# Earlier loading and transposing of the spatial weights in the opening phase, with new PSUM banks for them and for the last input tile, and a reordered gating step on the Vector engine

A Trainium2 kernel in raw Bass, reviewed for correctness before it was run.

## The reference

~~~python
import math
import jax, jax.numpy as jnp
from jax import lax
import numpy as np
D_MODEL = 1024
BATCH = 1
SEQ = 512
DEPTH = 2
CONV_CH = D_MODEL // 2
CONV_WIDTH = 31
SGU_CH = D_MODEL // 2
SGU_GROUPS = 8
SGU_GROUP_CH = SGU_CH // SGU_GROUPS
SGU_CHUNK = 128
EVEN_IN = 2 * CONV_CH + 2 * SGU_CH
ATTN_GROUPS = ((128, 1), (512, 4), (2048, 16))
N_ATTN_GROUPS = len(ATTN_GROUPS)
HEADS_PER_GROUP = 8
HEAD_DIM = 128
ATTN_WIDTH = HEADS_PER_GROUP * HEAD_DIM
ODD_IN = N_ATTN_GROUPS * 3 * ATTN_WIDTH
ATTN_BLOCK = 128
ROT_DIM = HEAD_DIM // 4
ROPE_THETA = 500000.0
FFN_HIDDEN = ((-(-8 * D_MODEL // 3) + 255) // 256) * 256
N_EVEN = (DEPTH + 1) // 2
N_ODD = DEPTH // 2
DN_ALPHA = (2.0 * DEPTH) ** 0.25
DN_BETA = (8.0 * DEPTH) ** -0.25
LN_EPS = 1e-5
kernel_name = 'hybrid_conv_sgu_dilated_attn_deepnorm'
def layer_norm(x, g, b):
    xf = x.astype(jnp.float32)
    mu = jnp.mean(xf, axis=-1, keepdims=True)
    xc = xf - mu
    var = jnp.mean(xc * xc, axis=-1, keepdims=True)
    y = xc * lax.rsqrt(var + LN_EPS)
    return (y * g.astype(jnp.float32) + b.astype(jnp.float32)).astype(x.dtype)
def partial_rope(t, positions):
    half = ROT_DIM // 2
    inv_freq = ROPE_THETA ** (-jnp.arange(0, ROT_DIM, 2, dtype=jnp.float32) / ROT_DIM)
    ang = positions.astype(jnp.float32)[..., None] * inv_freq
    cos = jnp.cos(ang)[:, :, None, :]
    sin = jnp.sin(ang)[:, :, None, :]
    tf = t.astype(jnp.float32)
    r1, r2, rest = tf[..., :half], tf[..., half:ROT_DIM], tf[..., ROT_DIM:]
    out = jnp.concatenate([r1 * cos - r2 * sin, r2 * cos + r1 * sin, rest], axis=-1)
    return out.astype(t.dtype)
def dilated_window_attention(q, k, v, dilation, steps):
    B, S, H, Dh = q.shape
    Q = ATTN_BLOCK
    L = -(-S // dilation)
    L = -(-L // Q) * Q
    nb = L // Q
    S_pad = L * dilation
    pad = ((0, 0), (0, S_pad - S), (0, 0), (0, 0))
    def to_streams(t):
        t = jnp.pad(t, pad).reshape(B, L, dilation, H, Dh)
        return t.transpose(0, 2, 3, 1, 4).reshape(B, dilation, H, nb, Q, Dh)
    def with_prev(t):
        prev = jnp.pad(t, ((0, 0), (0, 0), (0, 0), (1, 0), (0, 0), (0, 0)))[:, :, :, :-1]
        return jnp.concatenate([prev, t], axis=4)
    qs = to_streams(q)
    kb = with_prev(to_streams(k))
    vb = with_prev(to_streams(v))
    s = jnp.einsum('brhnqd,brhnkd->brhnqk', qs, kb,
                   preferred_element_type=jnp.float32) * (Dh ** -0.5)
    qi = jnp.arange(Q)[:, None]
    kj = jnp.arange(2 * Q)[None, :]
    dist = Q + qi - kj
    band = (dist >= 0) & (dist <= steps)
    has_prev = (jnp.arange(nb)[:, None, None] > 0) | (kj[None] >= Q)
    valid = band[None] & has_prev
    s = jnp.where(valid, s, -jnp.inf)
    m = jnp.max(s, axis=-1, keepdims=True)
    p = jnp.exp(s - m)
    denom = jnp.sum(p, axis=-1, keepdims=True)
    o = jnp.einsum('brhnqk,brhnkd->brhnqd', p, vb.astype(jnp.float32)) / denom
    lse = (m + jnp.log(denom))[..., 0]
    o = o.reshape(B, dilation, H, L, Dh).transpose(0, 3, 1, 2, 4).reshape(B, S_pad, H, Dh)[:, :S]
    lse = lse.reshape(B, dilation, H, L).transpose(0, 3, 1, 2).reshape(B, S_pad, H)[:, :S]
    return o, lse
def conv_sgu_mixer(x, w_in, conv_w, conv_b, conv_ln_g, conv_ln_b,
                   sgu_ln_g, sgu_ln_b, w_spatial, b_spatial, w_out):
    B, S, _ = x.shape
    h = x @ w_in
    a_val = h[..., :CONV_CH]
    a_gate = h[..., CONV_CH:2 * CONV_CH]
    z = h[..., 2 * CONV_CH:]
    a = a_val * jax.nn.sigmoid(a_gate)
    a = lax.conv_general_dilated(a, conv_w[:, None, :].astype(a.dtype), window_strides=(1,),
                                 padding=[(CONV_WIDTH - 1, 0)],
                                 dimension_numbers=('NWC', 'WIO', 'NWC'),
                                 feature_group_count=CONV_CH) + conv_b
    a = jax.nn.silu(layer_norm(a, conv_ln_g, conv_ln_b))
    z = jax.nn.gelu(z, approximate=False)
    u, v = z[..., :SGU_CH], z[..., SGU_CH:]
    v = layer_norm(v, sgu_ln_g, sgu_ln_b).reshape(B, S // SGU_CHUNK, SGU_CHUNK, SGU_GROUPS, SGU_GROUP_CH)
    causal = jnp.tril(jnp.ones((SGU_CHUNK, SGU_CHUNK), dtype=w_spatial.dtype))
    sv = jnp.einsum('hts,bnshc->bnthc', w_spatial * causal, v) + b_spatial.T[None, None, :, :, None]
    g = u * sv.reshape(B, S, SGU_CH)
    return jnp.concatenate([a, g], axis=-1) @ w_out
def dilated_attention_mixer(x, positions, w_qkv, w_out):
    B, S, _ = x.shape
    qkv = (x @ w_qkv).reshape(B, S, N_ATTN_GROUPS, 3, HEADS_PER_GROUP, HEAD_DIM)
    outs, lses = [], []
    for gi, (window, dilation) in enumerate(ATTN_GROUPS):
        q = partial_rope(qkv[:, :, gi, 0], positions)
        k = partial_rope(qkv[:, :, gi, 1], positions)
        v = qkv[:, :, gi, 2]
        o, lse = dilated_window_attention(q, k, v, dilation, window // dilation)
        outs.append(o)
        lses.append(lse)
    wts = jax.nn.softmax(jnp.stack(lses, axis=0), axis=0)
    o = jnp.sum(wts[..., None] * jnp.stack(outs, axis=0), axis=0)
    return o.reshape(B, S, ATTN_WIDTH).astype(x.dtype) @ w_out
def swiglu(x, w_gate, w_up, w_down):
    return (jax.nn.silu(x @ w_gate) * (x @ w_up)) @ w_down
def setup_inputs(seed: int = 0) -> dict:
    key = jax.random.key(seed)
    ks = jax.random.split(key, 20)
    f32 = jnp.float32
    def nrm(k, shape, scale):
        return jax.random.normal(k, shape, f32) * scale
    x = jax.random.normal(ks[0], (BATCH, SEQ, D_MODEL), f32)
    positions = jnp.broadcast_to(jnp.arange(SEQ, dtype=jnp.int32), (BATCH, SEQ))
    ev_w_in = nrm(ks[1], (N_EVEN, D_MODEL, EVEN_IN), D_MODEL ** -0.5)
    ev_conv_w = nrm(ks[2], (N_EVEN, CONV_WIDTH, CONV_CH), CONV_WIDTH ** -0.5)
    ev_conv_b = nrm(ks[3], (N_EVEN, CONV_CH), 0.02)
    ev_conv_ln_g = 1.0 + nrm(ks[4], (N_EVEN, CONV_CH), 0.05)
    ev_conv_ln_b = nrm(ks[5], (N_EVEN, CONV_CH), 0.02)
    ev_sgu_ln_g = 1.0 + nrm(ks[6], (N_EVEN, SGU_CH), 0.05)
    ev_sgu_ln_b = nrm(ks[7], (N_EVEN, SGU_CH), 0.02)
    ev_w_spatial = nrm(ks[8], (N_EVEN, SGU_GROUPS, SGU_CHUNK, SGU_CHUNK), SGU_CHUNK ** -0.5)
    ev_b_spatial = 1.0 + nrm(ks[9], (N_EVEN, SGU_GROUPS, SGU_CHUNK), 0.1)
    ev_w_out = nrm(ks[10], (N_EVEN, CONV_CH + SGU_CH, D_MODEL), DN_BETA * (CONV_CH + SGU_CH) ** -0.5)
    od_w_qkv = nrm(ks[11], (N_ODD, D_MODEL, ODD_IN), D_MODEL ** -0.5)
    od_w_out = nrm(ks[12], (N_ODD, ATTN_WIDTH, D_MODEL), DN_BETA * ATTN_WIDTH ** -0.5)
    ffn_w_gate = nrm(ks[13], (DEPTH, D_MODEL, FFN_HIDDEN), D_MODEL ** -0.5)
    ffn_w_up = nrm(ks[14], (DEPTH, D_MODEL, FFN_HIDDEN), D_MODEL ** -0.5)
    ffn_w_down = nrm(ks[15], (DEPTH, FFN_HIDDEN, D_MODEL), DN_BETA * FFN_HIDDEN ** -0.5)
    ln_g = 1.0 + nrm(ks[16], (DEPTH, 2, D_MODEL), 0.05)
    ln_b = nrm(ks[17], (DEPTH, 2, D_MODEL), 0.02)
    return {'x': x, 'positions': positions,
            'ev_w_in': ev_w_in, 'ev_conv_w': ev_conv_w, 'ev_conv_b': ev_conv_b,
            'ev_conv_ln_g': ev_conv_ln_g, 'ev_conv_ln_b': ev_conv_ln_b,
            'ev_sgu_ln_g': ev_sgu_ln_g, 'ev_sgu_ln_b': ev_sgu_ln_b,
            'ev_w_spatial': ev_w_spatial, 'ev_b_spatial': ev_b_spatial, 'ev_w_out': ev_w_out,
            'od_w_qkv': od_w_qkv, 'od_w_out': od_w_out,
            'ffn_w_gate': ffn_w_gate, 'ffn_w_up': ffn_w_up, 'ffn_w_down': ffn_w_down,
            'ln_g': ln_g, 'ln_b': ln_b}
def reference(x, positions, ev_w_in, ev_conv_w, ev_conv_b, ev_conv_ln_g, ev_conv_ln_b,
              ev_sgu_ln_g, ev_sgu_ln_b, ev_w_spatial, ev_b_spatial, ev_w_out,
              od_w_qkv, od_w_out, ffn_w_gate, ffn_w_up, ffn_w_down, ln_g, ln_b):
    for layer in range(DEPTH):
        i = layer // 2
        if layer % 2 == 0:
            h = conv_sgu_mixer(x, ev_w_in[i], ev_conv_w[i], ev_conv_b[i], ev_conv_ln_g[i], ev_conv_ln_b[i],
                               ev_sgu_ln_g[i], ev_sgu_ln_b[i], ev_w_spatial[i], ev_b_spatial[i], ev_w_out[i])
        else:
            h = dilated_attention_mixer(x, positions, od_w_qkv[i], od_w_out[i])
        x = layer_norm(DN_ALPHA * x + h, ln_g[layer, 0], ln_b[layer, 0])
        x = layer_norm(DN_ALPHA * x + swiglu(x, ffn_w_gate[layer], ffn_w_up[layer], ffn_w_down[layer]),
                       ln_g[layer, 1], ln_b[layer, 1])
    return x
_drawn_inputs = setup_inputs
def setup_inputs(seed=0):
    import zlib
    import numpy as np
    out = dict(_drawn_inputs(seed))
    spreads = {}
    factors = {'ev_conv_b': 8.0,
     'ev_conv_ln_g': 6.241,
     'ev_conv_ln_b': 25.919,
     'ev_sgu_ln_g': 8.0,
     'ev_sgu_ln_b': 43.976,
     'ev_b_spatial': 3.469}
    for name, (base, spread) in spreads.items():
        noise = np.random.default_rng([zlib.crc32(name.encode()), seed]).standard_normal(out[name].shape)
        drawn = base * np.exp(spread * noise) if base else spread * noise
        out[name] = __import__('jax').numpy.asarray(drawn.astype(out[name].dtype))
    for name, factor in factors.items():
        out[name] = (out[name] * factor).astype(out[name].dtype)
    return out
~~~

## The kernel before

This version passed the check below.

Parts that the change does not touch are left out, as marked.

~~~python
from contextlib import ExitStack
import numpy as np
import concourse.bass as bass
from concourse import mybir
F32 = mybir.dt.float32
F32R = mybir.dt.float32r
I32 = mybir.dt.int32
ACT = mybir.ActivationFunctionType
ALU = mybir.AluOpType
AXX = mybir.AxisListType.X
P = 128
D_MODEL = 1024
SEQ = 512
TILES = SEQ // P
KD = D_MODEL // P
CONV_CH = D_MODEL // 2
CONV_WIDTH = 31
PAD = CONV_WIDTH - 1
CC = CONV_CH // P
SGU_GROUPS = 8
GROUP_CH = CONV_CH // SGU_GROUPS
HEADS = 8
DH = 128
ROT = DH // 4
ROPE_THETA = 500000.0
NG = 3
DIL = 4
FFN = 2816
KF = FFN // P
ALPHA = 4.0 ** 0.25
EPS = 1e-5
SCALE = float(DH) ** -0.5
MASKED = -3.0e38
SHIFT_TILES = TILES - 1
SCALED_PARTS = 5
SLAB = 1024
RING = 4
N_IN, N_OUT, N_UP, N_DOWN, N_ATT = 16, 8, 2 * KF, KF, 72
S_IN = 0
# ... lines 40 to 42 left out
S_ATT = S_DOWN0 + N_DOWN
# ... lines 44 to 46 left out
N_SLABS = S_DOWN1 + N_DOWN
QUAD = 4
TURNS = HEADS // QUAD
QK_SLABS = QUAD * NG * 2
V_SLABS = NG * 4
TURN_SLABS = QK_SLABS + V_SLABS
BLOCKS_A = 2 * TILES - 1
BLOCKS = BLOCKS_A + 2 * TILES
PLAIN_TILES = 2
UNITS = KF - PLAIN_TILES
HALF = SEQ // 2
WARM_PRODUCTS = 10
KH = KD // 2
HT_FIRST = 3
HT_RING = 9
C_FAR, C_NEAR, C_UT, C_FREQ, C_SIGN = 0, 256, 640, 768, 769
N_CONST = 770
CONST_ROOM = 816
MT = P // DIL
TWO_PI = 2.0 * np.pi
BIG = 2048.0
PI_A = (6.25, 17.0 / 512.0)
# ... lines 69 to 73 left out
ROUND_MAGIC = 1.5 * 2.0 ** 23
PI_SAFE = 3.1415925
def constant_table():
    c = np.zeros((P, N_CONST), np.float32)
    row, col = np.arange(P)[:, None], np.arange(P)[None, :]
    own = np.where(row >= col, 0.0, MASKED)
# ... lines 80 to 84 left out
    c[:, C_NEAR:C_NEAR + 384] = np.concatenate([near_own, near_prev, near_own], 1)
    c[:, C_UT:C_UT + P] = col >= row
    half = ROT // 2
    freq = (ROPE_THETA ** (-np.arange(0, ROT, 2, dtype=np.float64) / ROT)).astype(np.float32)
    c[:, C_FREQ] = np.tile(freq, P // half)
    c[:, C_SIGN] = np.tile(np.concatenate([np.ones(half), -np.ones(half)]), P // ROT)
    return c
def trunk(nc, x, positions, ev_w_in, ev_conv_w, ev_conv_b, ev_conv_ln_g, ev_conv_ln_b, ev_sgu_ln_g,
          ev_sgu_ln_b, ev_w_spatial, ev_b_spatial, ev_w_out, od_w_qkv, od_w_out, ffn_w_gate, ffn_w_up,
          ffn_w_down, ln_g, ln_b, ident_in, const_in, out):
    ctx = ExitStack()
    with ctx:
        def sb(name, shape, dt=F32, scope=ctx):
            return scope.enter_context(nc.sbuf_tensor(name, shape, dt))
        def sem(name):
            return ctx.enter_context(nc.semaphore(name))
# ... lines 101 to 106 left out
        w_lo = [sb(f"w_lo{j}", [P, SLAB], F32R) for j in range(RING)]
        ident = sb("ident", [P, P])
        ones = sb("ones", [P, P])
        cos_t = sb("cos_t", [ROT, SEQ])
        sin_t = sb("sin_t", [ROT, SEQ])
        cst = sb("cst", [P, CONST_ROOM])
        norm_g = sb("norm_g", [P, D_MODEL])
        norm_b = sb("norm_b", [P, D_MODEL])
# ... lines 115 to 123 left out
        pq = ctx.enter_context(nc.psum_tensor("pq", [P, 8, 512], F32))
        ps = [pq[:, j, :] for j in (1, 2, 5, 6, 0, 3, 4, 7)]
        with ExitStack() as s:
            mix_hi = sb("mix_hi", [P, KD, SEQ], F32R, s)
# ... lines 128 to 131 left out
            v_tok = sb("v_tok", [P, TILES, CONV_CH], F32, s)
            wsp_raw = sb("wsp_raw", [P, SGU_GROUPS, P], F32, s)
            wsp_t = sb("wsp_t", [P, SGU_GROUPS, P], F32, s)
            b_sp = sb("b_sp", [P, CC, P], F32, s)
            sig = sb("sig", [P, 2, SEQ], F32, s)
# ... lines 137 to 163 left out
        with ExitStack() as s:
# ... lines 165 to 184 left out
            v_rows = nc.dram_tensor("v_rows", (TURNS, SEQ, QUAD * DH), F32, kind="Internal").ap()
            far_rows = nc.dram_tensor("far_rows", (TURNS, SEQ * 2 * QUAD), F32, kind="Internal").ap()
            fac_rows = nc.dram_tensor("fac_rows", (TURNS, SEQ * QUAD), F32, kind="Internal").ap()
# ... lines 188 to 193 left out
        rot_loaded = sem("rot_loaded")
        wsp_loaded = sem("wsp_loaded")
        par_loaded = sem("par_loaded")
        sgu_loaded = sem("sgu_loaded")
        ln_loaded = [sem(f"ln_loaded{e}") for e in range(4)]
        cst_loaded = sem("cst_loaded")
        out_stored = sem("out_stored")
        ones_set = sem("ones_set")
# ... lines 202 to 204 left out
        par_set = sem("par_set")
        wsp_turned = sem("wsp_turned")
        wsp_set = sem("wsp_set")
        xt_turned = sem("xt_turned")
        xt_hi_set = sem("xt_hi_set")
        xt_set = sem("xt_set")
        sig_set = sem("sig_set")
        a_set = sem("a_set")
# ... lines 213 to 317 left out
        CONV_B, CONV_G, CONV_O, SGU_G, SGU_B = (CC * CONV_WIDTH + n * CC for n in range(5))
        def halves(a):
            return a.rearrange("p (a n) -> p a n", a=2)
        def plain(slab):
            return slab - sum(min(max(slab - up - RING, 0), N_UP - RING) for up in (S_UP0, S_UP1))
        def unit_stage(up, par):
            first = (up + 2 * par) % RING
            return stage[:, first, :], stage[:, first + 1, :], stage[:, first:first + 2, :].rearrange(
                "p a (b n) -> p (a b) n", n=512)
        def unit_loaded(up, u, par):
            return 16 * ((up + RING + 2 * par) // RING + 1) + 8 * (u - par)
        def unit_banks(par):
            return (pq[:, 5, :], pq[:, 4, :], pq[:, 6, :]) if par else (pq[:, 1, :], pq[:, 0, :], pq[:, 2, :])
        def half_chunks(a):
            return a.rearrange("p (k n) -> p k n", n=P)
        def tile_banks(i):
            return pq[:, 2 * i:2 * i + 2, :]
        def by_stream(a):
            return a.rearrange("p (r m) -> p r m", r=DIL)
        def x_columns(e, t, half, i):
            chunks = t[:, 4 * half:4 * half + 4, :]
            if e == 2:
                return chunks.rearrange("p c (r m) -> p c r m", r=DIL)[:, :, :, i * MT:(i + 1) * MT]
            return chunks[:, :, i * P:(i + 1) * P]
        def x_turned(e, bank):
            if e == 2:
                return bank.rearrange("p (c m r) -> p c r m", r=DIL, m=MT)
            return bank.rearrange("p (c n) -> p c n", n=P)
        def turn_bank(e, i, half):
            return ps[i + 2 + 2 * half] if e == 2 and i >= 2 else pq[:, 2 * i + half, :]
        def conv_taps(slab):
            start = sum(count for s, count in after_slab.items() if s < slab)
            return [(n, *pool_taps[n]) for n in range(start, start + after_slab.get(slab, 0))]
        def qk_slab(s, c=0):
            h, g = divmod(s, NG)
            return S_ATT + h // QUAD * TURN_SLABS + 2 * (h % QUAD * NG + g) + c
        def v_slab(turn, k):
            return S_ATT + turn * TURN_SLABS + QK_SLABS + k
        def scored(s):
            h, g = divmod(s, NG)
            return (far_done, 2 * h + g) if g else (near_done, h + 1)
        def quarter_copied(head, q):
            if 0 < head < QUAD:
                return pt_act, 2 + 4 * (head - 1) + q + 1
            if q % 2:
                return pt_dve, 2 * max(0, head - QUAD + 1) + q // 2 + 1
            return pt_act, (0 if head == 0 else 14 + 2 * (head - QUAD)) + q // 2 + 1
        def turned_probs(head):
            return probs[(head - 5) // 2][:, :] if head in (5, 7) else probs_t[:, :]
        def head_rows(head):
            t_hi, t_lo = (ot_hi, ot_lo) if head < QUAD else (xt_hi, xt_lo)
            return t_hi[:, head % QUAD, :], t_lo[:, head % QUAD, :]
        def quarter(q):
            return q * 512, min(512, BLOCKS * P - q * 512)
        class Link:
            def __init__(self, eng, which):
                self.eng, self.sem, self.n = eng, which, 0
            def mark(self, ins):
                ins.then_inc(self.sem, 1)
# ... lines 377 to 415 left out
        def _(sp):
            def load_view(slab, turns, view):
                slot = slab % RING
                behind_units = [(up // S_UP1, slab - up - N_UP) for up in (S_UP0, S_UP1)
                                if up + N_UP <= slab < up + N_UP + RING]
                if behind_units:
                    layer, j = behind_units[0]
                    sp.wait_ge(d_lo_set if j % 2 else s4_set, layer * UNITS + UNITS - 1 + j // 2)
                elif slab >= RING:
                    sp.wait_ge(w_lo_ready, plain(slab - RING) + 1 + RING * turns)
                dst = w_stage[slot][:, :].rearrange("p (k n) -> p k n", k=view.shape[1])
                sp.dma_start(dst, view).then_inc(w_loaded[slot], 16)
            def load(slab):
                load_view(slab, 0, slab_view(slab))
            def load_ln(e, layer, which):
                if e:
                    sp.wait_ge(x_normed, 2 * SHIFT_TILES * e)
                    sp.wait_ge(x_normed_end, 2 * e)
                if e == 2:
                    sp.wait_ge(qk_set, HEADS * NG)
                for dst, src in ((norm_g, ln_g), (norm_b, ln_b)):
                    sp.dma_start(dst[:, :], src[layer, which:which + 1, :].partition_broadcast(P)
                                 ).then_inc(ln_loaded[e], 16)
            sp.dma_start(ident[:, :], ident_in).then_inc(ident_loaded, 16)
            for i in range(TILES):
                sp.dma_start(x_res[:, i, :], x[0, i * P:(i + 1) * P, :]).then_inc(x_loaded[i], 16)
                if i == 1:
                    load(0)
            for slab in range(1, RING):
                load(slab)
            sp.dma_start(par_rows[0:CONV_WIDTH, 0:CONV_CH], ev_conv_w[0]).then_inc(par_loaded, 16)
            for n, src in enumerate((ev_conv_b, ev_conv_ln_g, ev_conv_ln_b, ev_sgu_ln_g, ev_sgu_ln_b)):
                sp.dma_start(par_rows[4 * n:4 * n + 4, CONV_CH:CONV_CH + P],
                             src[0].rearrange("(c p) -> c p", p=P)).then_inc(par_loaded, 16)
            load(RING)
            sp.dma_start(wsp_raw[:, :, :], ev_w_spatial[0].rearrange("h t s -> t h s")).then_inc(wsp_loaded, 16)
            sp.dma_start(cst[:, 0:N_CONST], const_in).then_inc(cst_loaded, 16)
            load(RING + 1)
            for half in range(2):
                rows = ev_b_spatial[0].rearrange("(c two) t -> two c t", two=2)[half:half + 1]
                sp.dma_start(b_sp[half * GROUP_CH:(half + 1) * GROUP_CH, :, :], rows.broadcast_to([GROUP_CH, CC, P])
                             ).then_inc(sgu_loaded, 16)
            for slab in range(RING + 2, RING + 4):
                load(slab)
            load_ln(0, 0, 0)
            for slab in range(RING + 4, S_UP0):
                load(slab)
            def load_up(first, layer):
                gate_up = [w[layer].rearrange("(k p) (s n) -> p k s n", p=P, n=P) for w in (ffn_w_gate, ffn_w_up)]
                base = layer * UNITS
                for t in range(2):
                    for j in range(RING):
                        load_view(first + RING * t + j, 0, gate_up[j % 2][:, :, 2 * t + j // 2, :])
                with sp.Fori(2, N_UP // RING) as t:
                    for j in range(RING):
                        slot = (first + j) % RING
                        sp.wait_ge(d_lo_set if j % 2 else s4_set, base + 2 * t - 3 + j // 2)
                        sp.dma_start(w_stage[slot].rearrange("p (k n) -> p k n", n=P),
                                     gate_up[j % 2][:, :, 2 * t + j // 2, :]).then_inc(w_loaded[slot], 16)
            def load_down(first, layer, e):
                load(first)
                load(first + 1)
                load_ln(e, layer, 1)
                for slab in range(first + 2, first + N_DOWN):
                    load(slab)
            load_up(S_UP0, 0)
            for q in range(TILES):
                sp.dma_start(pos_i[q * ROT:(q + 1) * ROT], positions[:, q * P:(q + 1) * P].partition_broadcast(ROT)
                             ).then_inc(rot_loaded, 16)
            load_down(S_DOWN0, 0, 1)
            for slab in range(S_ATT, S_OUT1):
                load(slab)
            load_ln(2, 1, 0)
            for slab in range(S_OUT1, S_UP1):
                load(slab)
            load_up(S_UP1, 1)
            load_down(S_DOWN1, 1, 3)
            for i in range(SHIFT_TILES):
                sp.wait_ge(x_normed, 2 * (3 * SHIFT_TILES + i + 1))
                sp.dma_start(out[0, i * P:(i + 1) * P, :], x_res[:, i, :]).then_inc(out_stored, 16)
            for half in range(2):
                cols = slice(half * 512, (half + 1) * 512)
                sp.wait_ge(x_normed_end, 2 * 3 + half + 1)
                sp.dma_start(out[0, SHIFT_TILES * P:SEQ, cols], x_res[:, SHIFT_TILES, cols]).then_inc(out_stored, 16)
            sp.wait_ge(out_stored, 16 * (TILES + 1))
        @block.gpsimd
        def _(pool):
# ... lines 503 to 528 left out
            def keep_x(e, up):
                pool.wait_ge(w_used, plain(up))
                pool.wait_ge(xt_set, 2 * TILES * (e + 1) + 4)
                for half in range(2):
                    k = slice(half * KH, (half + 1) * KH)
# ... lines 534 to 572 left out
        def _(pe):
# ... lines 574 to 588 left out
            def columns_behind_norm(first, banks, e):
                pe.wait_ge(xt_set, 2 * TILES * (e + 1) + 4)
                for j, bank in enumerate(banks):
                    slab_ready(first + j)
                    columns(first + j, bank, (0, 2))
                    if j == 1:
                        turn_x(e + 1, 2)
                        turn_x(e + 1, 3)
                pe.wait_ge(xt_set, 2 * TILES * (e + 2))
                for j, bank in enumerate(banks):
                    columns(first + j, bank, (2, TILES)).then_inc(w_used, 1)
            def tokens(slab, base, width, bank, t_hi, t_lo, tile, first, end):
                hi, lo = (w[slab % RING][:, base:base + width] for w in (w_hi, w_lo))
                o = bank[:, 0:width]
                pe.matmul(o, t_hi[:, tile * P:(tile + 1) * P], hi, start=first, stop=False)
                pe.matmul(o, t_hi[:, tile * P:(tile + 1) * P], lo, start=False, stop=False)
                return pe.matmul(o, t_lo[:, tile * P:(tile + 1) * P], hi, start=False, stop=end)
            def turn_x(e, i):
                for half in range(2):
                    bank = turn_bank(e, i, half)
                    if e and i < SHIFT_TILES:
                        pe.wait_ge(x_normed, 2 * ((e - 1) * SHIFT_TILES + i) + half + 1)
                    elif e:
                        pe.wait_ge(x_normed_end, 2 * (e - 1) + half + 1)
                    for c in range(4):
                        col = (4 * half + c) * P
                        last = pe.transpose(bank[:, c * P:(c + 1) * P], x_res[:, i, col:col + P], ident[:, :])
                    last.then_inc(xt_turned, 1)
            pe.wait_ge(ones_set, 1)
            for _ in range(WARM_PRODUCTS):
                pe.matmul(ps[7][:, 0:P], ones[:, :], ones[:, :], start=True, stop=True)
            pe.wait_ge(ident_loaded, 16)
            for i in range(TILES):
                pe.wait_ge(x_loaded[i], 16)
                turn_x(0, i)
            pe.wait_ge(xt_set, 4)
            pe.wait_ge(w_hi_ready, 1)
            first_hi, first_lo = (w[0][:, :].rearrange("p (k n) -> p k n", n=P) for w in (w_hi, w_lo))
            for k in range(KD):
                pe.matmul(ps[0][:, 0:2 * P], first_hi[:, k, :], xt_hi[:, k, 0:2 * P], start=(k == 0), stop=False)
                pe.matmul(ps[0][:, 0:2 * P], first_hi[:, k, :], xt_lo[:, k, 0:2 * P], start=False, stop=False)
            slab_ready(0)
            for k in range(KD):
                pe.matmul(ps[0][:, 0:2 * P], first_lo[:, k, :], xt_hi[:, k, 0:2 * P], start=False, stop=(k == KD - 1))
            def turn_parameters():
                pe.wait_ge(par_loaded, 16 * 6)
                for c in range(CC):
                    pe.transpose(ps[4][:, c * CONV_WIDTH:(c + 1) * CONV_WIDTH],
                                 par_rows[0:CONV_WIDTH, c * P:(c + 1) * P], ident[0:CONV_WIDTH, 0:CONV_WIDTH])
                pe.transpose(ps[4][:, CC * CONV_WIDTH:CC * (CONV_WIDTH + 5)], par_rows[0:5 * CC, CONV_CH:CONV_CH + P],
                             ident[0:5 * CC, 0:5 * CC]).then_inc(par_turned, 1)
                pe.wait_ge(wsp_loaded, 16)
                for half in range(2):
                    for h in range(4):
                        last = pe.transpose(ps[5 + half][:, h * P:(h + 1) * P], wsp_raw[:, 4 * half + h, :],
                                            ident[:, :])
                    last.then_inc(wsp_turned, 1)
            def sum_spatial():
                pe.wait_ge(ones_set, 1)
                pe.wait_ge(wsp_set, 2)
                for h in range(SGU_GROUPS):
                    half = (h % 2) * GROUP_CH
                    last = pe.matmul(ps[5][half:half + GROUP_CH, h // 2 * P:(h // 2 + 1) * P], ones[:, 0:GROUP_CH],
                                     wsp_t[:, h, :], start=True, stop=True)
                last.then_inc(offset_summed, 1)
            pe.wait_ge(xt_set, 2 * TILES)
            for c in range(CC):
                slab = S_IN + 2 * c
                if c >= 2:
                    pe.wait_ge(a_set, c - 1)
                for j in range(2):
                    slab_ready(slab + j)
                    columns(slab + j, 2 * (c % 2) + j, (2 if c + j == 0 else 0, TILES)).then_inc(w_used, 1)
                if c == 0:
                    turn_parameters()
                if c == 1:
                    sum_spatial()
            pe.wait_ge(par_set, 1)
            pe.wait_ge(offset_set, 1)
            for s in range(4):
                slab = S_IN + 8 + s
                slab_ready(slab)
                for i in range(TILES):
                    if s == 0 and i == 2:
                        pe.wait_ge(a_set, 3)
# ... lines 674 to 679 left out
            def spatial(pair):
                for n in range(TILES):
                    for h in (2 * pair, 2 * pair + 1):
                        half = (h % 2) * GROUP_CH
                        last = pe.matmul(ps[pair_banks[pair]][half:half + GROUP_CH, n * P:(n + 1) * P],
                                         v_tok[:, n, h * GROUP_CH:(h + 1) * GROUP_CH], wsp_t[:, h, :],
                                         start=True, stop=True)
                last.then_inc(sv_done, 1)
# ... lines 688 to 709 left out
            def gating_rows(half):
                for s in range(2):
# ... lines 712 to 715 left out
                    for i in (0, 2, 3, 1) if half else range(TILES):
# ... lines 717 to 720 left out
                        for k in range(2):
                            row = CC + 2 * s + k
                            last = tokens(slab, 512 * k, 512, pq[:, 2 * i + half, :], mix_hi[:, row, :], mix_lo[:, row, :],
                                          i, s == 0 and k == 0, False)
                        if half == 0 and s == 1 and i == 1:
# ... lines 726 to 729 left out
            def both_halves(slab, t_hi, t_lo, i, first, end):
                for half in range(2):
                    last = tokens(slab, 512 * half, 512, pq[:, 2 * i + half, :], t_hi, t_lo, i, first, end)
                return last
            def whole_rows(slab, t_hi, t_lo, order=range(TILES), first=False, banks_read=None):
# ... lines 735 to 853 left out
            feed_forward(0, S_UP0, S_DOWN0, 1)
            pe.wait_ge(cst_loaded, 16)
            def project(s):
                if s == 0:
# ... lines 858 to 895 left out
            def turn_quarter(h, q, bank):
                for b in range(4 * q, min(4 * q + 4, BLOCKS)):
                    last = pe.transpose(ps[bank][:, (b % 4) * P:(b % 4 + 1) * P], probs[h % QUAD][:, b * P:(b + 1) * P],
                                        ident[:, :])
                last.then_inc(pt_done, 1)
            def turn_all_probs(h, before=None):
# ... lines 902 to 995 left out
        def _(act):
# ... lines 997 to 1011 left out
            def norm(e, following):
# ... lines 1013 to 1025 left out
                def scale(i):
                    act.wait_ge(x_gained, e * TILES + i + 1)
                    act.wait_ge(ln_scale, e * SHIFT_TILES + i + 1)
                    if i < 2:
                        for half in range(2):
                            act.activation(x_res[:, i, half * 512:(half + 1) * 512], pq[:, 2 * i + half, :], ACT.Copy,
                                           scale=rstd[:, i:i + 1]).then_inc(x_scaled, 1)
                    else:
# ... lines 1034 to 1383 left out
        def _(dve):
            link = Link(dve, dve_link)
            def x_low(e, i):
                for half in range(2):
                    n = 2 * TILES * e + 2 * i + half + 1
                    dve.wait_ge(xt_hi_set, n)
                    dve.tensor_tensor(x_columns(e, xt_lo, half, i), x_turned(e, turn_bank(e, i, half)[:, :]),
                                      x_columns(e, xt_hi, half, i).bitcast(F32), ALU.subtract).then_inc(xt_set, 1)
            def norm_in(e, i):
                if i < TILES - 1:
# ... lines 1394 to 1413 left out
            def norm_end(e, i):
                dve.wait_ge(ln_std, e * TILES + i + 1)
                link.mark(dve.reciprocal(rstd[:, i:i + 1], std[:, i:i + 1]))
                link.wait()
                dve.wait_ge(x_gained, e * TILES + i + 1)
                for half in range(2):
                    cols = slice(half * 512, (half + 1) * 512)
                    dve.scalar_tensor_tensor(out=x_res[:, i, cols], in0=pq[:, 2 * i + half, :], scalar=rstd[:, i:i + 1],
                                             in1=norm_b[:, cols], op0=ALU.mult, op1=ALU.add).then_inc(x_normed_end, 1)
            def norm(e):
                def low(i):
                    if e < 3:
                        x_low(e + 1, i)
                norm_in(e, 0)
                norm_gain(e, 0)
                norm_scale(e, 0)
                norm_in(e, 1)
                norm_gain(e, 1)
                norm_scale(e, 1)
                norm_in(e, 2)
                low(0)
                low(1)
                norm_gain(e, 2)
                norm_scale(e, 2)
                norm_in(e, 3)
                norm_gain(e, 3)
                norm_end(e, 3)
                low(2)
                low(3)
            for i in range(TILES):
                x_low(0, i)
            def gate_in(c):
                dve.wait_ge(sig_set, c + 1)
                dve.tensor_tensor(a_pad[:, c, PAD:PAD + SEQ], ps[2 * (c % 2)][:, :], sig[:, c % 2, :], ALU.mult
                                  ).then_inc(a_set, 1)
            self_tap = {}
            def taps(*steps):
                for c, w in steps:
                    src = a_pad[:, c, w:w + SEQ]
                    weight = par[:, c * CONV_WIDTH + w:c * CONV_WIDTH + w + 1]
                    bias = par[:, CONV_B + c:CONV_B + c + 1]
                    part = ps[6 + c % 2][:, :]
                    last = w == (dve_taps[c] if c < 2 else CONV_WIDTH) - 1
                    if w == 0:
                        ins = dve.tensor_scalar(part, src, weight, bias, ALU.mult, ALU.add)
                    else:
                        link.wait(self_tap[c])
                        ins = dve.scalar_tensor_tensor(out=acc[:, c, :] if last else part, in0=src, scalar=weight,
                                                       in1=part, op0=ALU.mult, op1=ALU.add)
                    if last:
                        ins.then_inc(sum_begun if c < 2 else acc_set, 1)
                    else:
                        self_tap[c] = link.mark(ins)
            gate_in(0)
            dve.wait_ge(wsp_loaded, 16)
            for half in range(2):
                if half == 0:
                    dve.wait_ge(cst_loaded, 16)
                dve.wait_ge(wsp_turned, half + 1)
                dve.tensor_tensor(wsp_t[:, 4 * half:4 * half + 4, :],
                                  ps[5 + half][:, :].rearrange("p (h n) -> p h n", n=P),
                                  cst[:, C_UT:C_UT + P].unsqueeze(1).broadcast_to([P, 4, P]), ALU.mult).then_inc(wsp_set, 1)
            dve.wait_ge(a_set, 1)
            dve.wait_ge(par_set, 1)
            dve.wait_ge(wsp_set, 2)
            taps(*((0, w) for w in range(14)))
            gate_in(1)
            dve.wait_ge(a_set, 2)
            taps(*(step for w in range(3) for step in ((0, 14 + w), (1, w))))
            taps(*((1, w) for w in range(3, 14)))
            gate_in(2)
            dve.wait_ge(offset_summed, 1)
            dve.wait_ge(sgu_loaded, 16 * 2)
            offsets = slice(SGU_B, SGU_B + CC)
            link.mark(dve.tensor_scalar(par[:, offsets], par[:, offsets], float(CONV_CH), None, ALU.mult))
            link.wait()
            for c in range(CC):
                ins = dve.scalar_tensor_tensor(out=b_sp[:, c, :], in0=ps[5][:, c * P:(c + 1) * P],
                                               scalar=par[:, SGU_B + c:SGU_B + c + 1], in1=b_sp[:, c, :],
                                               op0=ALU.mult, op1=ALU.add)
            ins.then_inc(offset_set, 1)
            dve.wait_ge(a_set, 3)
            taps(*(step for w in range(3) for step in ((1, 14 + w), (2, w))))
            taps(*((2, w) for w in range(3, 9)))
            gate_in(3)
            dve.wait_ge(a_set, 4)
            rest = [step for w in range(22) for step in ((2, 9 + w), (3, w))] + [(3, w) for w in range(22, CONV_WIDTH)]
            before, after = 28, 3
            taps(*rest[:before])
            for i in range(TILES):
                dve.wait_ge(v_gelu, i + 1)
                link.mark(dve.bn_stats(stats[:, 6 * (i % 2):6 * (i % 2) + 6], v_tok[:, i, :]))
                link.wait()
                dve.bn_aggr(mean_var[:, i, :], stats[:, 6 * (i % 2):6 * (i % 2) + 6]).then_inc(v_var, 1)
            taps(*rest[before:before + after])
            dve.wait_ge(v_std, 1)
            link.mark(dve.reciprocal(rstd[:, 0:TILES], std[:, 0:TILES]))
            link.wait()
            dve.scalar_tensor_tensor(out=shift[:, 0:TILES], in0=mean_var[:, :, 0], scalar=-1.0, in1=rstd[:, 0:TILES],
                                     op0=ALU.mult, op1=ALU.mult).then_inc(v_scale, 1)
            taps(*rest[before + after:])
            def gated(c):
                value = ps[pair_banks[c]][:, :]
                dve.wait_ge(sv_done, c + 1)
                dve.wait_ge(u_set, c + 1)
                link.mark(dve.scalar_tensor_tensor(out=value.rearrange("p (n t) -> p n t", t=P),
                                                   in0=value.rearrange("p (n t) -> p n t", t=P),
                                                   scalar=par[:, SGU_G + c:SGU_G + c + 1],
                                                   in1=b_sp[:, c, :].unsqueeze(1).broadcast_to([P, TILES, P]),
                                                   op0=ALU.mult, op1=ALU.add))
                link.wait()
                dve.tensor_tensor(value, value, u_t[:, c, :], ALU.mult).then_inc(g_set, 1)
            def gated_low(c):
                dve.wait_ge(mixhi_set, c + 1)
                dve.tensor_tensor(mix_lo[:, CC + c, :], ps[pair_banks[c]][:, :], mix_hi[:, CC + c, :].bitcast(F32),
                                  ALU.subtract).then_inc(mixlo_set, 1)
            gated(0)
            gated(1)
            gated_low(0)
            gated_low(1)
            gated(2)
            dve.wait_ge(mean_done, 1)
            for c in range(CC):
                dve.tensor_tensor(a_pad[:, c, 0:SEQ], acc[:, c, :], ps[3][:, :], ALU.subtract).then_inc(xc_set, 1)
            gated(3)
            gated_low(2)
            gated_low(3)
            dve.wait_ge(sq_set, CC)
            link.mark(dve.tensor_tensor(acc[:, 2, :], acc[:, 2, :], acc[:, 3, :], ALU.add))
            link.mark(dve.tensor_tensor(acc[:, 0, :], acc[:, 0, :], acc[:, 1, :], ALU.add))
            link.wait()
            dve.tensor_tensor(acc[:, 0, :], acc[:, 0, :], acc[:, 2, :], ALU.add).then_inc(sq_sum_set, 1)
            dve.wait_ge(std_set, 1)
            link.mark(dve.reciprocal(sig[:, 0, :], sig[:, 0, :]))
            link.wait()
            dve.wait_ge(sq_set, CC)
            for c in range(CC):
                dve.tensor_tensor(a_pad[:, c, 0:SEQ], a_pad[:, c, 0:SEQ], sig[:, 0, :], ALU.mult).then_inc(y_set, 1)
            for c in range(CC):
                dve.wait_ge(mixhi_set, CC + c + 1)
                dve.tensor_tensor(mix_lo[:, c, :], mixed[:, c % 2, :], mix_hi[:, c, :].bitcast(F32), ALU.subtract
                                  ).then_inc(mixlo_set, 1)
            norm(0)
            def rotary_angles(part):
                ang, k, r_lo = rot_tmp[:, 0, :], rot_tmp[:, 1, :], rot_tmp[:, 2, :]
                def turns_of(src, scale, phase):
                    link.mark(dve.tensor_scalar(k, src, scale, phase, ALU.mult, ALU.add))
                    link.wait()
                    link.mark(dve.tensor_scalar(k, k, ROUND_MAGIC, None, ALU.add))
                    link.wait()
                    link.mark(dve.tensor_scalar(k, k, -ROUND_MAGIC, None, ALU.add))
                    link.wait()
                def take(dst, src, part):
                    link.mark(dve.scalar_tensor_tensor(out=dst, in0=k, scalar=-part, in1=src, op0=ALU.mult, op1=ALU.add))
                    link.wait()
                if part == 0:
                    dve.wait_ge(rot_loaded, 16 * TILES)
                    dve.wait_ge(cst_loaded, 16)
                    link.mark(dve.tensor_copy(ang, pos_i))
                    link.wait()
                    link.mark(dve.tensor_scalar(ang, ang, cst[:, C_FREQ:C_FREQ + 1], None, ALU.mult))
                    link.wait()
                    turns_of(ang, 1.0 / (BIG * TWO_PI), 0.0)
# ... lines 1577 to 1596 left out
                else:
                    dve.wait_ge(tables_set, 2)
                    link.mark(dve.tensor_scalar(sin_t[:, :], sin_t[:, :], cst[0:ROT, C_SIGN:C_SIGN + 1], None, ALU.mult))
                    link.wait()
            def feed_forward(layer, up, e):
# ... lines 1602 to 1608 left out
                def x_sums():
                    by_tile = [pq[:, 4 + half:8:2, :].rearrange("p i (k n) -> p i k n", n=P) for half in range(2)]
                    def tiled(a):
                        return a.rearrange("p k (i n) -> p i k n", n=P)
# ... lines 1613 to 1635 left out
                def sum31(u, par, static=None):
# ... lines 1637 to 1639 left out
                    if static != 0:
                        dve.wait_ge(s12_lo_set, base + u)
                        dve.wait_ge(s3_lo_set, base + u)
                    dve.tensor_tensor(sums[:, 0:2, :], blocks[:, 2:3, :].broadcast_to([P, 2, 512]), blocks[:, 0:4:3, :],
                                      ALU.add).then_inc(s31_set, 1)
                def sum2(u, par, static=None):
# ... lines 1646 to 1759 left out
            def rotate(s):
                g = s % NG
                dve.wait_ge(qk_copied, s + 1)
                src = pq[0:ROT, 4 * (s % 2) + 1:4 * (s % 2) + 3, :]
                rows = qk[0:ROT, s % 2, :, :]
                other = rot[ROT:2 * ROT, :, :]
                cosv, sinv = (cos_s, sin_s) if g else (cos_t[:, :], sin_t[:, :])
                def products(dst, table):
                    if g:
                        return [dve.tensor_tensor(dst, src, table.unsqueeze(1).broadcast_to([ROT, 2, SEQ]), ALU.mult)]
                    return [dve.tensor_tensor(dst[:, c, :].rearrange("p (i r m) -> p i r m", r=DIL, m=MT),
                                              src[:, c, :].rearrange("p (r i m) -> p i r m", r=DIL, m=MT),
# ... lines 1772 to 1785 left out
            def maxima(h, far):
                hq = h % QUAD
                top = st_far[:, :, 0, hq] if far else st_near[:, 0, hq, :]
                pair = cst[:, C_NEAR + P:C_NEAR + 3 * P] if not far else cst[:, C_FAR:C_FAR + 2 * P]
                pair = pair.unsqueeze(1).broadcast_to([P, 2, 2 * P])
                def masked(dst, bank):
                    return dve.tensor_tensor(dst.rearrange("p (a n) -> p a n", a=2),
# ... lines 1793 to 1800 left out
                else:
                    dve.wait_ge(near_done, h + 1)
                    dst = probs[hq][:, 0:BLOCKS_A * P]
                    dve.tensor_tensor(dst[:, 0:384], ps[4][:, P:512], cst[:, C_NEAR:C_NEAR + 384], ALU.add)
                    link.mark(masked(dst[:, 384:896], 5))
                    link.wait()
# ... lines 1807 to 1887 left out
_INS = ["x", "positions", "ev_w_in", "ev_conv_w", "ev_conv_b", "ev_conv_ln_g", "ev_conv_ln_b", "ev_sgu_ln_g",
        "ev_sgu_ln_b", "ev_w_spatial", "ev_b_spatial", "ev_w_out", "od_w_qkv", "od_w_out", "ffn_w_gate",
        "ffn_w_up", "ffn_w_down", "ln_g", "ln_b"]
def kernel(**inputs):
# ... lines 1892 to 1894 left out
    arrays, args = {}, []
    given = [(n, inputs[n]) for n in _INS] + [("ident", np.eye(P, dtype=np.float32)), ("const", constant_table())]
    for name, value in given:
        a = np.ascontiguousarray(value)
        arrays[f"in_{name}_dram"] = a
        args.append(nc.dram_tensor(f"in_{name}_dram", a.shape, mybir.dt.from_np(a.dtype), kind="ExternalInput").ap())
    args.append(nc.dram_tensor("out_0_dram", (1, SEQ, D_MODEL), F32, kind="ExternalOutput").ap())
# ... lines 1902 to 1905 left out
~~~

## The change

The change pulls the spatial-gating weights forward. Their load and the constant table's load are issued among the first input loads, their eight transposes run between input tiles 1 and 2, and the Vector engine applies the causal mask right after the input tiles are split. That takes the work out of the stretch between the first projections and the convolution taps. To make room, the transposes take PSUM banks 6 and 7, and input tile 3 reuses banks 2 and 3 once tile 1 has been split. The third gating product also moves behind the mean subtraction, so that the normalisation chain starts sooner.

~~~diff
--- before.py
+++ after.py
@@ -343,9 +343,13 @@
             if e == 2:
                 return bank.rearrange("p (c m r) -> p c r m", r=DIL, m=MT)
             return bank.rearrange("p (c n) -> p c n", n=P)
         def turn_bank(e, i, half):
+            if e == 0 and i == 3:
+                return pq[:, 2 + half, :]
             return ps[i + 2 + 2 * half] if e == 2 and i >= 2 else pq[:, 2 * i + half, :]
+        def wsp_bank(half):
+            return pq[:, 6 + half, :]
         def conv_taps(slab):
             start = sum(count for s, count in after_slab.items() if s < slab)
             return [(n, *pool_taps[n]) for n in range(start, start + after_slab.get(slab, 0))]
         def qk_slab(s, c=0):
@@ -440,17 +444,18 @@
             for i in range(TILES):
                 sp.dma_start(x_res[:, i, :], x[0, i * P:(i + 1) * P, :]).then_inc(x_loaded[i], 16)
                 if i == 1:
                     load(0)
-            for slab in range(1, RING):
+                    sp.dma_start(wsp_raw[:, :, :], ev_w_spatial[0].rearrange("h t s -> t h s")).then_inc(wsp_loaded, 16)
+            load(1)
+            sp.dma_start(cst[:, 0:N_CONST], const_in).then_inc(cst_loaded, 16)
+            for slab in range(2, RING):
                 load(slab)
             sp.dma_start(par_rows[0:CONV_WIDTH, 0:CONV_CH], ev_conv_w[0]).then_inc(par_loaded, 16)
             for n, src in enumerate((ev_conv_b, ev_conv_ln_g, ev_conv_ln_b, ev_sgu_ln_g, ev_sgu_ln_b)):
                 sp.dma_start(par_rows[4 * n:4 * n + 4, CONV_CH:CONV_CH + P],
                              src[0].rearrange("(c p) -> c p", p=P)).then_inc(par_loaded, 16)
             load(RING)
-            sp.dma_start(wsp_raw[:, :, :], ev_w_spatial[0].rearrange("h t s -> t h s")).then_inc(wsp_loaded, 16)
-            sp.dma_start(cst[:, 0:N_CONST], const_in).then_inc(cst_loaded, 16)
             load(RING + 1)
             for half in range(2):
                 rows = ev_b_spatial[0].rearrange("(c two) t -> two c t", two=2)[half:half + 1]
                 sp.dma_start(b_sp[half * GROUP_CH:(half + 1) * GROUP_CH, :, :], rows.broadcast_to([GROUP_CH, CC, P])
@@ -618,11 +623,18 @@
             for _ in range(WARM_PRODUCTS):
                 pe.matmul(ps[7][:, 0:P], ones[:, :], ones[:, :], start=True, stop=True)
             pe.wait_ge(ident_loaded, 16)
             for i in range(TILES):
+                if i == 2:
+                    pe.wait_ge(wsp_loaded, 16)
+                    for half in range(2):
+                        for h in range(4):
+                            last = pe.transpose(wsp_bank(half)[:, h * P:(h + 1) * P], wsp_raw[:, 4 * half + h, :], ident[:, :])
+                        last.then_inc(wsp_turned, 1)
+                if i == 3:
+                    pe.wait_ge(xt_set, 4)
                 pe.wait_ge(x_loaded[i], 16)
                 turn_x(0, i)
-            pe.wait_ge(xt_set, 4)
             pe.wait_ge(w_hi_ready, 1)
             first_hi, first_lo = (w[0][:, :].rearrange("p (k n) -> p k n", n=P) for w in (w_hi, w_lo))
             for k in range(KD):
                 pe.matmul(ps[0][:, 0:2 * P], first_hi[:, k, :], xt_hi[:, k, 0:2 * P], start=(k == 0), stop=False)
@@ -636,14 +648,8 @@
                     pe.transpose(ps[4][:, c * CONV_WIDTH:(c + 1) * CONV_WIDTH],
                                  par_rows[0:CONV_WIDTH, c * P:(c + 1) * P], ident[0:CONV_WIDTH, 0:CONV_WIDTH])
                 pe.transpose(ps[4][:, CC * CONV_WIDTH:CC * (CONV_WIDTH + 5)], par_rows[0:5 * CC, CONV_CH:CONV_CH + P],
                              ident[0:5 * CC, 0:5 * CC]).then_inc(par_turned, 1)
-                pe.wait_ge(wsp_loaded, 16)
-                for half in range(2):
-                    for h in range(4):
-                        last = pe.transpose(ps[5 + half][:, h * P:(h + 1) * P], wsp_raw[:, 4 * half + h, :],
-                                            ident[:, :])
-                    last.then_inc(wsp_turned, 1)
             def sum_spatial():
                 pe.wait_ge(ones_set, 1)
                 pe.wait_ge(wsp_set, 2)
                 for h in range(SGU_GROUPS):
@@ -1441,8 +1447,14 @@
                 low(2)
                 low(3)
             for i in range(TILES):
                 x_low(0, i)
+            dve.wait_ge(wsp_loaded, 16)
+            dve.wait_ge(cst_loaded, 16)
+            for half in range(2):
+                dve.wait_ge(wsp_turned, half + 1)
+                dve.tensor_tensor(wsp_t[:, 4 * half:4 * half + 4, :], wsp_bank(half).rearrange("p (h n) -> p h n", n=P),
+                                  cst[:, C_UT:C_UT + P].unsqueeze(1).broadcast_to([P, 4, P]), ALU.mult).then_inc(wsp_set, 1)
             def gate_in(c):
                 dve.wait_ge(sig_set, c + 1)
                 dve.tensor_tensor(a_pad[:, c, PAD:PAD + SEQ], ps[2 * (c % 2)][:, :], sig[:, c % 2, :], ALU.mult
                                   ).then_inc(a_set, 1)
@@ -1464,16 +1476,8 @@
                         ins.then_inc(sum_begun if c < 2 else acc_set, 1)
                     else:
                         self_tap[c] = link.mark(ins)
             gate_in(0)
-            dve.wait_ge(wsp_loaded, 16)
-            for half in range(2):
-                if half == 0:
-                    dve.wait_ge(cst_loaded, 16)
-                dve.wait_ge(wsp_turned, half + 1)
-                dve.tensor_tensor(wsp_t[:, 4 * half:4 * half + 4, :],
-                                  ps[5 + half][:, :].rearrange("p (h n) -> p h n", n=P),
-                                  cst[:, C_UT:C_UT + P].unsqueeze(1).broadcast_to([P, 4, P]), ALU.mult).then_inc(wsp_set, 1)
             dve.wait_ge(a_set, 1)
             dve.wait_ge(par_set, 1)
             dve.wait_ge(wsp_set, 2)
             taps(*((0, w) for w in range(14)))
@@ -1530,12 +1534,12 @@
             gated(0)
             gated(1)
             gated_low(0)
             gated_low(1)
-            gated(2)
             dve.wait_ge(mean_done, 1)
             for c in range(CC):
                 dve.tensor_tensor(a_pad[:, c, 0:SEQ], acc[:, c, :], ps[3][:, :], ALU.subtract).then_inc(xc_set, 1)
+            gated(2)
             gated(3)
             gated_low(2)
             gated_low(3)
             dve.wait_ge(sq_set, CC)
~~~

## The check

The check is the build for the chip, then a run in the instruction-level simulator with its race detector on. The run must end, and the outputs must be finite and agree with the reference within bounds. The ways it can end:

A. it passes
B. a data race: two accesses to the same memory (SBUF, PSUM or DRAM) that nothing orders, a PSUM bank conflict among them
C. a semaphore race: a wait that different increments can meet, or an increment or clear that is not ordered with a wait and can change what the wait sees
D. deadlock or hang: instructions wait on each other for ever, whether the build finds the cycle, the simulator stops, or the run times out
E. NaN or inf turns up in an output or on the way
F. wrong values: finite, but they differ from the reference by more than the check allows
G. a read of memory that was never written or still holds another tile's data, or an access out of bounds
H. the build refuses the kernel: no space, an operand or instruction that the hardware rules do not allow, or a check of the builder such as low-precision accumulation
I. the chip stops the program with an error

## The review, before the run

**Bank map.** `ps` lists banks (1, 2, 5, 6, 0, 3, 4, 7), so `ps[3]` is bank 6, `ps[5]` bank 3, `ps[6]` bank 4 and `ps[7]` bank 7. The spatial transposes formerly used `ps[5 + half]`, banks 3 and 4. They now use `pq[:, 6 + half, :]`, banks 6 and 7.

**Bank 6, the place that deserves the least trust.**
- PE writes bank 6 with the half 0 transposes. DVE reads it in the masked `tensor_tensor` that raises `wsp_set` to 1.
- The next writer is the input projection, `columns(slab + j, 2 * (c % 2) + j, ...)`. With c = 1 and j = 1 this is slab 3 into `ps[3]`, which is bank 6.
- Before it PE waits for `xt_set` 8, then `par_loaded` 96 inside `turn_parameters`, then `slab_ready(3)`.
- `xt_set` reaches 8 at `x_low(0, 3)`. The masked multiply follows that in DVE order, so 8 says nothing about the bank 6 read.
- `a_set` is waited for only `if c >= 2`. The first `wsp_set` wait on PE is in `sum_spatial`, called after both c = 1 projections.
- `slab_ready` is not shown. Its semaphores belong to the weight split. DVE's visible stream from `x_low` to `norm(0)` does none of that split, so it is ACT or Pool work.
- Pool could supply an order only if it waited for `a_set` before splitting slab 3. A wait there on `sum_begun` would deadlock, because that needs `gate_in(1)`, which needs slab 3.
- No chain therefore leads from DVE's read to PE's write. In practice slab 3 arrives well after `cst`, so values would probably be right, but nothing enforces it.
- The old layout was safe. Tile 3 left bank 6 under `xt_set` 8, and banks 3 and 4 were guarded by `wsp_set` 2 on PE and DVE. The Trainium skill's "PSUM — Partial Sum Buffer" also makes overlapping PE writes and DVE reads in one bank and quadrant a collision.

**Bank 7.** Warm-up products and the half 1 transposes are both PE work, in order. The next visible writer is DVE's c = 1 taps, behind `dve.wait_ge(wsp_set, 2)`. Safe.

**Banks 2 and 3.** Tile 3 overwrites tile 1 after `pe.wait_ge(xt_set, 4)`. Each `x_low` waited for `xt_hi_set`, so ACT's reads are covered too. The later writers, slab 1 into bank 2 and `sum_spatial` into bank 3, follow `xt_set` 8. ACT's high split must also use `turn_bank`; the existing special case for e == 2 suggests it does.

**Bank 1.** The first product still follows `xt_set` 4, which has only moved earlier. Safe.

**Bank 4.** The c = 0 taps overwrite tile 2's first half. `gate_in(0)` waits for `sig_set`, which follows PE's projection, which follows `xt_set` 8. Safe.

**Deadlock at the start.** SP issues `wsp_raw` after x tiles 0 and 1 and slab 0, with no wait in front. PE's stop at tile 2 therefore ends. `xt_set` 4 needs only tiles 0 and 1, already turned.

**Counts.** `wsp_turned` and `wsp_set` each still rise to 2. `wsp_loaded` and `cst_loaded` each get one 16, and `par_loaded` still gets 6 × 16.

**Moved `gated(2)`.** `g_set` keeps its order 0 to 3. DVE now waits for `mean_done` first, which hangs only if PE's mean product waits for the third gating result. Those PE lines are not shown. The mean uses `ps[3]` and the sums in `acc`, so this is a small risk.

**Reads and numerics.** `wsp_raw` and `cst` are waited for before use. Shapes, mask and dtypes are unchanged, and the masked product is the same arithmetic.

Chances: A 11%, B 80%, C 1%, D 4%, E 0.5%, F 1.5%, G 1%, H 0.5%, I 0.5%.

Forecast: B.

## The result

The version failed with a data race.

~~~text
PsumBankConflict: PSUM bank conflict (core 0): PE WRITE(pq) and the earlier DVE READ(pq) both use PSUM bank 6, partitions 0-31, and nothing orders them: the earlier instruction is DVE instruction #9 and engine PE is only synchronized with DVE instructions through #8. Two engines may not access one 2048-byte PSUM bank within the same 32-partition quadrant at the same time, reads included and whether or not their bytes overlap (here partitions 0-127 on DVE and 0-127 on PE): the bank is one single-ported RAM per partition and the hardware does not arbitrate. On trn2 the NEFF runs to completion and NRT reports TRAINIUM_NC_ERROR_TYPE_PSUM_COLLISION (NRT_EXEC_COMPLETED_WITH_ERR, code 1004), a colliding read can return corrupted data and a colliding Activation or DVE write is mostly dropped; measured for every pairing of a PE write, an Activation read or write and a DVE read or write in one block, clean across quadrants and across banks. Order the two with a semaphore wait, or put them on different banks. (neuron-cc's scheduler fences such pairs, in a pass concourse does not run; Tile serializes the accesses to each PSUM bank.)
Prior Instruction I-8521 : DVE TensorTensor wait:S[wsp_turned]>=1 out=[dt.float32@wsp_t_set:[[1024, 128], [1, 512]]] in=[dt.float32@pq_set+3072:[[4096, 128], [1, 512]], dt.float32@cst_set+640:[[816, 128], [0, 4], [1, 128]]] op=AluOpType.mult  update:S[wsp_set]++1
Current Instruction I-970 :  PE Matmult wait:S[w_lo_ready]>=4 out=[dt.float32@pq_set+3072:[[4096, 128], [1, 512]]] in=[dt.float32r@xt_hi_set:[[4096, 128], [1, 512]], dt.float32r@w_hi3_set:[[1024, 128], [1, 128]]] start_tensor_calc=True stop_tensor_calc=False tile_size=(128, 128) tile_position=(0, 0) 
~~~

## The repair

A later version passed the same check. Against the failing version:

~~~diff
--- before.py
+++ after.py
@@ -658,18 +658,20 @@
                                      wsp_t[:, h, :], start=True, stop=True)
                 last.then_inc(offset_summed, 1)
             pe.wait_ge(xt_set, 2 * TILES)
             for c in range(CC):
                 slab = S_IN + 2 * c
                 if c >= 2:
                     pe.wait_ge(a_set, c - 1)
                 for j in range(2):
                     slab_ready(slab + j)
+                    if c == 1 and j == 1:
+                        pe.wait_ge(wsp_set, 2)
                     columns(slab + j, 2 * (c % 2) + j, (2 if c + j == 0 else 0, TILES)).then_inc(w_used, 1)
                 if c == 0:
                     turn_parameters()
                 if c == 1:
                     sum_spatial()
             pe.wait_ge(par_set, 1)
             pe.wait_ge(offset_set, 1)
             for s in range(4):
                 slab = S_IN + 8 + s
~~~

## Why

**The fault.** The change moves the spatial transposes into banks 6 and 7 with `return pq[:, 6 + half, :]`. It also moves DVE's masked multiply of those banks to a place right after the four `x_low(0, i)` calls. PE's next write to bank 6 was left with no wait that covers this multiply.

**Counting DVE.** `x_low` issues two `tensor_tensor` instructions for each tile, one per half, and each raises `xt_set` by 1. Four tiles give DVE instructions #1 to #8 and `xt_set` 8. The half 0 multiply is then #9, which is the instruction the tool names. Its input is `pq_set+3072`, and 3072 / 512 is bank 6. It waits for `wsp_turned` ≥ 1 and raises `wsp_set`.

**Counting PE.**
- PE passes `pe.wait_ge(xt_set, 2 * TILES)`, which is `xt_set` ≥ 8. That proves DVE through #8 and no further, matching "only synchronized with DVE instructions through #8".
- The loop then runs c = 0, j = 0 and 1, and `turn_parameters`. The failing version has no `wsp_turned` or `wsp_set` work left in that function.
- At c = 1, j = 1 the slab is `S_IN + 2 * c` + j = 3 and the bank index is `2 * (c % 2) + j` = 3. `ps[3]` is bank 6.
- The tool's matmul fits: it writes 512 columns at `pq_set+3072`, reads `w_hi3_set` and waits for `w_lo_ready` ≥ 4.
- The loop's `a_set` wait starts only at c = 2. The first `wsp_set` wait in PE's visible stream is in `sum_spatial`, called after this write.

So the matmul that starts slab 3 may run before, during or after DVE's read of the transposed weights.

**Why the earlier version was ordered.** The transposes stood in `ps[5 + half]`, banks 3 and 4. PE's next visible write to bank 3 is in `sum_spatial`, behind `pe.wait_ge(wsp_set, 2)`. Bank 4's next visible writer is DVE itself, in the c = 0 taps, behind the same count. Bank 6 held input tile 3, whose readers `xt_set` 8 did cover. The change gave bank 6 a new reader and kept the old guard.

**The repair.** It adds `if c == 1 and j == 1:` with `pe.wait_ge(wsp_set, 2)`, placed after `slab_ready` and before the `columns` call that writes bank 6. In the printed code `wsp_set` is raised only by the two masked multiplies, so the value 2 means both have completed. This is a real order between the read and the write, and so a cure.

A count of 1 would suffice for bank 6 if the first increment is the half 0 multiply's, as DVE's program order suggests (not run). The wait adds no cycle. Everything the multiplies need from PE, `xt_turned` and `wsp_turned`, is issued before it, and SP's loads of `wsp_raw` and `cst` have no wait in front.

The repair touches nothing else. The same check passed with the moved loads, the early transposes, tile 3 in banks 2 and 3 and the later `gated(2)` all still in place. Those parts did not need changing to pass it.

**Not settled.** The evidence does not show whether the two accesses would have overlapped in time, or whether the values would have been wrong.

## On a chip

It could do harm on a chip: the Trainium skill's "PSUM — Partial Sum Buffer" states that a TensorE write and a VectorE read in one bank and quadrant at the same time raise `PSUM_COLLISION`, end the run with status 1004 and can give the reader wrong data. By the code, a projection that began before the multiply had read the bank would also replace the transposed spatial weights with projection values. Whether the timing on a chip would bring the two together is not shown.

## The review in hindsight

The review forecast B and named the exact pair: DVE's half 0 masked multiply and PE's slab 3 projection in bank 6. The deciding step was "The masked multiply follows that in DVE order, so 8 says nothing about the bank 6 read", joined with the index count that sends c = 1, j = 1 to `ps[3]`. The tool's #8 and #9 are the same count.

Two sentences were looser than the rest. "Pool could supply an order only if it waited for `a_set`" is too narrow, since a wait on `wsp_set` before slab 3 was made ready would have ordered the pair as well. "In practice slab 3 arrives well after `cst`" rests on SP's issue order alone. The Trainium skill's "DMA: Bandwidth & Descriptors" says that completion is not FIFO per issuing engine. The first was one step towards "No chain therefore leads from DVE's read to PE's write"; that conclusion held all the same, as the tool's message shows. The second was not needed for the forecast of B.

Its 4% for a hang, with the moved `gated(2)` left open, was a fair reserve while the mean product's lines were left out. The repaired version kept that move and passed.

## What to carry to other kernels

When data moves to another PSUM bank, find the next writer of the new bank on every engine and the wait that stands between the new reader and that writer. A guard that suited the bank's former contents may count only events that happen before the new reader. A semaphore count proves nothing about work placed in the raising engine's stream after the instruction that raised it. Here the repair waited on the count that the reader itself raises, just before the bank was written again; check too that no other increment can meet such a wait.
